# A change to a kernel

A Trainium2 kernel in raw Bass. Each change is traced through the code before it is run; then its result is given, and at the end why.

## The inputs

From the reference program:

~~~python
D_MODEL = 1024
BATCH = 1
SEQ = 256
DEPTH = 4
CHUNK = 64
N_MIXERS = 3
EPS = 1e-6
DSA_HEADS = 16
DSA_HEAD_DIM = D_MODEL // DSA_HEADS
IDX_HEADS = 8
IDX_DIM = 64
TOPK_MAX = 256
Q_BLOCK = CHUNK
DSA_IN = 3 * D_MODEL + IDX_HEADS * IDX_DIM + IDX_DIM + IDX_HEADS
NEG_INF = -1e30
RWKV_HEAD = 64
RWKV_HEADS = D_MODEL // RWKV_HEAD
LORA_DECAY = 64
LORA_A = 64
LORA_GATE = 128
GN_EPS = 64e-5
S5_GROUP = 16
S5_GROUPS = D_MODEL // S5_GROUP
S5_STATE = 64
DT_MIN = 1e-3
DT_MAX = 1e-1
D_FF = 2816
CONV_W = 3
N_A = (DEPTH + 2) // 3
N_B = (DEPTH + 1) // 3
N_C = DEPTH // 3
kernel_name = 'hybrid_dsa_rwkv7_s5_convffn'
~~~

The reference program's inputs, by name, type and shape:

~~~text
x: float32 [1, 256, 1024]
norm_mix: float32 [4, 1024]
norm_ffn: float32 [4, 1024]
dsa_w_in: float32 [2, 1024, 3656]
dsa_q_norm: float32 [2, 64]
dsa_k_norm: float32 [2, 64]
dsa_kidx_norm: float32 [2, 64]
dsa_w_out: float32 [2, 1024, 1024]
rwkv_mu: float32 [1, 6, 1024]
rwkv_w_rkv: float32 [1, 3, 1024, 1024]
rwkv_w0: float32 [1, 1024]
rwkv_w1: float32 [1, 1024, 64]
rwkv_w2: float32 [1, 64, 1024]
rwkv_a0: float32 [1, 1024]
rwkv_a1: float32 [1, 1024, 64]
rwkv_a2: float32 [1, 64, 1024]
rwkv_g1: float32 [1, 1024, 128]
rwkv_g2: float32 [1, 128, 1024]
rwkv_k_k: float32 [1, 1024]
rwkv_k_a: float32 [1, 1024]
rwkv_r_k: float32 [1, 16, 64]
rwkv_ln_g: float32 [1, 1024]
rwkv_ln_b: float32 [1, 1024]
rwkv_w_out: float32 [1, 1024, 1024]
s5_a_re: float32 [1, 64, 64]
s5_a_im: float32 [1, 64, 64]
s5_log_step: float32 [1, 64]
s5_b_re: float32 [1, 64, 64, 16]
s5_b_im: float32 [1, 64, 64, 16]
s5_c_re: float32 [1, 64, 16, 64]
s5_c_im: float32 [1, 64, 16, 64]
s5_d: float32 [1, 1024]
s5_w_glu: float32 [1, 1024, 2048]
s5_b_glu: float32 [1, 2048]
ffn_w_up: float32 [4, 1024, 5632]
ffn_conv_w: float32 [4, 3, 5632]
ffn_conv_b: float32 [4, 5632]
ffn_w_down: float32 [4, 2816, 1024]
~~~

## The kernel

This version passes the check below. Parts that the changes do not touch are left out, as marked.

~~~python
from contextlib import ExitStack
import numpy as np
import concourse.bass as bass
from concourse import mybir
ALU = mybir.AluOpType
ACT = mybir.ActivationFunctionType
AX_X = mybir.AxisListType.X
F32 = mybir.dt.float32
F32R = mybir.dt.float32r
P = 128
D = 1024
T = 256
# ... lines 13 to 23 left out
FC = F // P
# ... lines 25 to 30 left out
ROUND = 6
# ... lines 32 to 68 left out
        self.sem, self.n = sem, 0
# ... lines 70 to 73 left out
class Plan:
# ... lines 75 to 84 left out
    def weights(self, key, dmas=1, split=False):
        if split:
            self.split[key] = len(self.split_tiles)
            self.split_tiles.append(key)
            if key[1] != "v" and key[1:2] + key[3:] != ("down", 2):
# ... lines 90 to 98 left out
def make_plan(layers):
# ... lines 100 to 107 left out
    for L in layers:
# ... lines 109 to 128 left out
        simple([(L, "up", i) for i in range(2 * FC // 2)], split=True)
        for m in range(4):
            for g in range(3):
                plan.weights((L, "down", m, g), split=True)
            for b in range(2):
                plan.fill((L, "down", m, b), DOWN_BANKS[m] + b)
            for g in range(3):
                plan.used[(L, "down", m, g)] = (("down_part", L), 2 * m + g + 1) if g < 2 else \
                    ("bank_full", plan.bank[(L, "down", m, 1)])
    return plan
def trunk(nc, A, out, layers=(0, 1, 2, 3)):
    plan = make_plan(layers)
    ctx = ExitStack()
    with ctx:
        sems = {}
        def sem(*name):
            if name not in sems:
                sems[name] = ctx.enter_context(nc.semaphore("_".join(str(x) for x in name)))
            return sems[name]
# ... lines 148 to 183 left out
        def col(name, i=0, r=0):
            i += PAR[name][0]
            return par[:, i:i + 1] if isinstance(r, int) else par[:, bass.ds(r * ROUND + i, 1)]
        def bank_of(key):
            return banks[plan.bank[key][0]]
        def wait_full(eng, key, more=0):
            b, n = plan.bank[key]
            eng.wait_ge(sem("bank_full", b), more + n)
        per_layer = dict(tap2_done=2 * FC, tap1_done=2 * FC, taps_done=2 * FC, silu_done=FC // 2,
                         inner_ready=FC // 2, inner_rounded=FC // 2, gated_done=FC // 2, down_part=8, scaled=2,
# ... lines 194 to 197 left out
        mlp_names = ("tap2_done", "tap1_done", "taps_done", "silu_done", "inner_ready", "inner_rounded", "gated_done",
                     "down_part", "scaled")
        def since(name, L):
            if name not in per_layer:
                return 0
            earlier = [x for x in layers if x < L and (name in mlp_names or x % 3 == 0)]
            return per_layer[name] * len(earlier)
# ... lines 205 to 207 left out
        hT = slot_view(16, DC, T)
        sq = [slot_view(8, DC, T), slot_view(13, DC, T)]
        def updates(L, ffn=0):
            return 4 * (1 + 2 * layers.index(L) + ffn)
        freed = {}
        for L in layers:
            if L % 3 == 0:
                for i in range(4):
                    freed[(L, "q", i)] = (("q_raw", L), i + 1)
                    freed[(L, "k", i)] = (("k_raw", L), i + 1)
                    freed[(L, "v", i)] = (("v_ready", L), i + 1)
                for i in range(2):
                    freed[(L, "i", i)] = (("qi_ready", L), i + 1)
                freed[(L, "s", 0)] = (("ki_raw", L), 2)
            if L % 3 == 1:
                for i in range(4):
                    for n, s in enumerate("krv"):
                        freed[(L, s, i)] = (("rkv_ready", L), 4 * n + i + 1)
                    freed[(L, "w", i)] = (("wa_ready", L), 2 * i + 2)
                    freed[(L, "a", i)] = (("wa_ready", L), 8 + 2 * i + 2)
                    freed[(L, "g", i)] = (("g_ready", L), i + 1)
                freed[(L, "lora1", 0)] = (("lora_ready", L), 3)
            if L % 3 == 2:
                for m in range(4):
                    freed[(L, "glu", 2 * m)] = (("glu_ready", L), m + 1)
                    freed[(L, "glu", 2 * m + 1)] = (("glu_gate", L), 2 * m + 2)
            else:
                for m in range(4):
                    freed[(L, "o", m)] = (("x_ready",), updates(L) + m + 1)
            for j in range(FC // 2):
                freed[(L, "up", 2 * j)] = (("taps_done", L), 4 * j + 2)
                freed[(L, "up", 2 * j + 1)] = (("taps_done", L), 4 * j + 4)
            for m in range(4):
                for b in range(2):
                    freed[(L, "down", m, b)] = (("x_ready",), updates(L, 1) + m + 1)
        by_fill = {v: k for k, v in plan.bank.items()}
        def wait_free(pe, key):
            b, n = plan.bank[key]
            if n > 1:
                name, value = freed[by_fill[(b, n - 1)]]
                done, offset = signal(name)
                pe.wait_ge(done, value + offset)
        PER_ROUND = ROUND // NSLOT * 16
        def landed(eng, key, r=0):
            _, slot, count = plan.tile[key]
            eng.wait_ge(sem("weights_in", slot), r * PER_ROUND + count)
            return ring[:, slot, :].rearrange("p (k n) -> p k n", n=TILE)
        def wait_used(eng, key, r=0):
            name, at = plan.used[key]
            if name == "bank_full":
                eng.wait_ge(sem("bank_full", at[0]), r + at[1])
            else:
                done, offset = signal(name)
                eng.wait_ge(done, at + offset)
        def wait_half(eng, key, r=0):
            if key in plan.half:
                eng.wait_ge(sem("tile_half"), r * ROUND + plan.half[key])
            elif key[1] == "down":
                wait_full(eng, (key[0], "down", key[2], 0))
            else:
                wait_used(eng, key, r)
        def half_done(key, mm, last_of_first):
            if last_of_first and key in plan.half:
                mm.then_inc(sem("tile_half"), 1)
        def rows_of(key):
            return min(DC, FC - key[3] * DC) if key[1] == "down" else DC
        def split_part(key, b, w):
            n = plan.split[key] % NSPLIT
            k = rows_of(key)
            return w[:, 0:k, b * P:(b + 1) * P], w_high[n][:, b, 0:k, :], w_low[n][:, b, 0:k, :]
        def round_weights(act, key, *blocks, r=0):
            n = plan.split[key]
            w = landed(act, key, r)
            for b in blocks or range(2):
                if n >= NSPLIT:
                    (wait_used if b else wait_half)(act, plan.split_tiles[n - NSPLIT], r)
                raw, high, _ = split_part(key, b, w)
                act.activation(high, raw, ACT.Copy).then_inc(sem("w_rounded", b), 1)
        def rest_of_weights(eng, key, b, r=0):
            n = plan.split[key]
            w = ring[:, plan.tile[key][1], :].rearrange("p (k n) -> p k n", n=TILE)
            raw, high, low = split_part(key, b, w)
            eng.wait_ge(sem("w_rounded", b), r * ROUND + n + 1)
            eng.tensor_tensor(low, raw, high.bitcast(F32), ALU.subtract).then_inc(sem("w_split", b), 1)
        def ahead(split, eng, key, *block, r=0):
            n = plan.split[key] + NSPLIT
            if n < len(plan.split_tiles) and (plan.split_tiles[n][0] == key[0] or plan.split_tiles[n][0] % 3 == 0):
                split(eng, plan.split_tiles[n], *block, r=r)
        def split_weights(pe, key, b, r=0):
            n = plan.split[key]
            pe.wait_ge(sem("w_split", b), r * ROUND + n + 1)
            return w_high[n % NSPLIT][:, b], w_low[n % NSPLIT][:, b]
        def product(pe, out_, lhs, rhs, start, stop):
            pe.matmul(out_, lhs[0], rhs[0], start=start, stop=False, skip_group_check=True)
            pe.matmul(out_, lhs[0], rhs[1], start=False, stop=False, skip_group_check=True)
            return pe.matmul(out_, lhs[1], rhs[0], start=False, stop=stop, skip_group_check=True)
        def norm_squares(act, n):
            for m in range(4):
                if m == (3 if n else 0):
                    act.activation(warm[:, n:n + 1], eps[:, 0:1], ACT.Sqrt)
                act.wait_ge(sem("x_ready"), 4 * n + m + 1)
                square_pair(act, n, m)
        def square_pair(act, n, m):
            act.activation(sq[n % 2][:, 2 * m:2 * m + 2, :], xT[:, 2 * m:2 * m + 2, :],
                           ACT.Square).then_inc(sem("squares"), 1)
        def gain_col(n, c):
            return col("norm_ffn" if n % 2 else "norm_mix", layers[n // 2] * DC + c)
        def round_early(act, n, m):
            if n and m == 3:
                act.activation(warm[:, n:n + 1], eps[:, 0:1], ACT.Sqrt)
            act.wait_ge(sem("x_ready"), 4 * n + m + 1)
            for c in (2 * m, 2 * m + 1):
                act.activation(early_parts[n % 2][0][:, c, :], xT[:, c, :], ACT.Identity,
                               scale=gain_col(n, c)).then_inc(sem("early_rounded"), 1)
            if n:
                square_pair(act, n, m)
        def split_early(dve, n, m):
            first = DC * h_splits(n)
            for c in (2 * m, 2 * m + 1):
                high, low = (x[:, c, :] for x in early_parts[n % 2])
                dve.wait_ge(sem("early_rounded"), first + c + 1)
                dve.scalar_tensor_tensor(out=low, in0=xT[:, c, :], scalar=gain_col(n, c), in1=high.bitcast(F32),
                                         op0=ALU.mult, op1=ALU.subtract).then_inc(sem("early_split"), 1)
        def add_squares(dve, n, m):
            if m == 0:
                return
            total = sq[n % 2][:, 0:2, :]
            dve.wait_ge(sem("squares"), 4 * n + m + 1)
            if m > 1:
                dve.wait_ge(sem("squares_added"), 3 * h_splits(n) + m - 1)
            dve.tensor_tensor(total, total, sq[n % 2][:, 2 * m:2 * m + 2, :], ALU.add).then_inc(sem("squares_added"), 1)
        def early_ready(pe, n, c):
            pe.wait_ge(sem("early_split"), DC * h_splits(n) + c + 1)
            if n and c == MEAN_AT:
                early_mean(pe, n)
        def early_mean(pe, n):
            pe.wait_ge(sem("squares_added"), 3 * (h_splits(n) + 1))
            for i in range(2):
                mm = pe.matmul(banks[7][:, 0:T], mean_all[:, :], sq[n % 2][:, i, :], start=i == 0, stop=i == 1)
            mm.then_inc(sem("mean_square"), 1)
        MEAN_AT = 4
        def norm_mean(pe, n):
            idle_turns(pe, 22)
            for c in range(DC):
                if c % 2 == 0:
                    pe.wait_ge(sem("squares"), 4 * n + c // 2 + 1)
                mm = pe.matmul(banks[7][:, 0:T], mean_all[:, :], sq[n % 2][:, c, :], start=c == 0, stop=c == DC - 1)
            mm.then_inc(sem("mean_square"), 1)
            idle_turns(pe, 30)
        def idle_turns(pe, n):
            for _ in range(n):
                pe.transpose(banks[6][:, 0:P], ident[:, :], ident[:, :])
        def norm_root(act, n):
            act.wait_ge(sem("mean_square"), n + 1)
            act.activation(rstd[:, :], banks[7][:, 0:T], ACT.Sqrt, bias=eps[:, 0:1]).then_inc(sem("root"), 1)
        def norm_scale(dve, n, gain, L, then=lambda c: None):
            dve.wait_ge(sem("root"), n + 1)
            dve.wait_ge(vector_step.sem, vector_step.mark(dve.reciprocal(rstd[:, :], rstd[:, :])))
            for c in range(DC + 1):
                if c < DC:
                    dve.scalar_tensor_tensor(out=hT[:, c, :], in0=xT[:, c, :], scalar=col(gain, L * DC + c),
                                             in1=rstd[:, :], op0=ALU.mult, op1=ALU.mult).then_inc(sem("h_ready"), 1)
                then(c)
                if c and splits_h(n):
                    dve.wait_ge(sem("h_rounded"), DC * h_splits(n) + c)
                    dve.tensor_tensor(x_low[:, c - 1, :], hT[:, c - 1, :], x_high[:, c - 1, :].bitcast(F32),
                                      ALU.subtract).then_inc(sem("h_split"), 1)
        def splits_h(n):
            return n % 2 == 1 or layers[n // 2] % 3 == 0
        def h_splits(n):
            return sum(splits_h(m) for m in range(n))
        def norm_round(act, n, key):
            for c in range(DC):
                wait_h(act, n, c)
                act.activation(x_high[:, c, :], hT[:, c, :], ACT.Copy).then_inc(sem("h_rounded"), 1)
                if c == 0:
                    ahead(round_weights, act, key)
        def norm_index(L, ffn):
            return 2 * layers.index(L) + ffn
        def wait_h(eng, n, c=DC - 1):
            eng.wait_ge(sem("h_ready"), DC * n + c + 1)
        def wait_split_h(pe, n, c=DC - 1):
            pe.wait_ge(sem("h_split"), DC * h_splits(n) + c + 1)
        def project(pe, key, x, ready=None, halfway=None):
            wait_free(pe, key)
            parts = {}
            for k, b in chunks_and_blocks(DC, ready):
                if ready and b == 0:
                    ready(k)
                if halfway and (k, b) == (0, 1):
                    halfway()
                if b not in parts:
                    parts[b] = split_weights(pe, key, b) if key in plan.split else landed(pe, key)
                out_, start, stop = bank_of(key)[:, b * T:(b + 1) * T], k == 0 and (b == 0 or not ready), k == DC - 1
                if key in plan.split:
                    mm = product(pe, out_, (parts[b][0][:, k, :], parts[b][1][:, k, :]), (x[0][:, k, :], x[1][:, k, :]),
                                 start, stop)
                    half_done(key, mm, b == 0 and k == DC - 1)
                else:
                    mm = pe.matmul(out_, parts[b][:, k, b * P:(b + 1) * P], x[:, k, :], start=start, stop=stop,
                                   skip_group_check=True)
            mm.then_inc(sem("bank_full", plan.bank[key][0]), 1)
        def chunks_and_blocks(n, as_ready):
            if as_ready:
                return [(k, b) for k in range(n) for b in range(2)]
            return [(k, b) for b in range(2) for k in range(n)]
        def project_tokens(pe, key, x, halfway):
            wait_free(pe, key)
            split_weights(pe, key, 0)
            split_weights(pe, key, 1)
            n = plan.split[key] % NSPLIT
            for b in range(TT):
                if b:
                    halfway()
                tok = slice(b * P, (b + 1) * P)
                for k in range(DC):
                    mm = product(pe, bank_of(key)[:, b * TILE:(b + 1) * TILE], (x[0][:, k, tok], x[1][:, k, tok]),
                                 (w_high[n][:, :, k, :], w_low[n][:, :, k, :]), k == 0, k == DC - 1)
            mm.then_inc(sem("bank_full", plan.bank[key][0]), 1)
        def add_residual(dve, L, s):
            for m in range(4):
                if m < 3:
                    ahead(rest_of_weights, dve, (L, s, m), 0)
                wait_full(dve, (L, s, m))
                pair = xT[:, 2 * m:2 * m + 2, :]
                dve.tensor_tensor(pair, pair, bank_of((L, s, m))[:, :].rearrange("p (a b) -> p a b", a=2),
                                  ALU.add).then_inc(sem("x_ready"), 1)
                dve.wait_ge(sem("x_ready"), updates(L) + m + 1)
                split_early(dve, norm_index(L, 1), m)
                add_squares(dve, norm_index(L, 1), m)
            ahead(rest_of_weights, dve, (L, s, 3), 0)
        def add_down(dve, L):
            for m in range(4):
# ... lines 441 to 446 stand in the diff
                    wait_full(dve, (L, "down", m, b))
                pair = xT[:, 2 * m:2 * m + 2, :]
                sums = psum[:, DOWN_BANKS[m]:DOWN_BANKS[m] + 2, :]
                if m < 3:
                    vector_step.mark(dve.tensor_tensor(pair, pair, sums[:, :, T:2 * T], ALU.add))
                    dve.wait_ge(vector_step.sem, vector_step.n)
                dve.tensor_tensor(pair, pair, sums[:, :, 0:T], ALU.add).then_inc(sem("x_ready"), 1)
                if before_dsa(L):
                    dve.wait_ge(sem("x_ready"), updates(L, 1) + m + 1)
                    split_early(dve, norm_index(L, 1) + 1, m)
                    add_squares(dve, norm_index(L, 1) + 1, m)
            ahead(rest_of_weights, dve, (L, "down", 3, 2), 0)
        def wait_slot(sp, key, r=0):
            n = plan.tile[key][0] - NSLOT
            if n >= 0:
                old = plan.tiles[n]
                if old in plan.split:
                    for b in range(2):
                        sp.wait_ge(sem("w_split", b), r * ROUND + plan.split[old] + 1)
                else:
                    wait_used(sp, old)
        def send(sp, key, pieces, r=0):
            slot = plan.tile[key][1]
            wait_slot(sp, key, r)
            dst = ring[:, slot, :].rearrange("p (k n) -> p k n", n=TILE)
            for place, src in pieces(dst):
                sp.dma_start(place, src).then_inc(sem("weights_in", slot), 16)
        def rows(w, c0, k0=0, kn=DC, cn=TILE):
            v = w.rearrange("(k p) n -> p k n", p=P)
            cols = slice(c0, c0 + cn) if isinstance(c0, int) else bass.ds(c0, cn)
            return v[:, k0:k0 + kn, cols]
        def send_plain(sp, key, w, c0):
            send(sp, key, lambda dst: [(dst, rows(w, c0))])
        def send_dsa(sp, L):
            w = A["dsa_w_in"][L // 3]
            for i in range(2):
                send_plain(sp, (L, "i", i), w, 3 * D + i * TILE)
            c = 3 * D + IDX_HEADS * HALF
            send(sp, (L, "s", 0), lambda dst: [(dst[:, :, 0:HALF], rows(w, c, cn=HALF)),
                                               (dst[:, :, HALF:P], rows(w, c, cn=HALF)),
                                               (dst[:, :, P:P + IDX_HEADS], rows(w, c + HALF, cn=IDX_HEADS))])
            for s in "kqv":
                for i in range(4):
                    send_plain(sp, (L, s, i), w, "qkv".index(s) * D + i * TILE)
            for i in range(4):
                send_plain(sp, (L, "o", i), A["dsa_w_out"][L // 3], i * TILE)
        UP_TILES = FC
        LOOPED = UP_TILES // ROUND - 1
        REST = ROUND * (LOOPED + 1)
        def send_mlp(sp, L):
            up, down = A["ffn_w_up"][L], A["ffn_w_down"][L]
            def up_tile(k, r=0):
                c0 = k % 2 * F + k // 2 * TILE
                send(sp, (L, "up", k), lambda dst: [(dst, rows(up, c0 + r * (ROUND // 2 * TILE)))], r)
            for k in range(ROUND):
                up_tile(k)
            with sp.Fori(0, LOOPED) as r:
                for k in range(ROUND, 2 * ROUND):
                    up_tile(k, r)
            for k in range(REST, UP_TILES):
                up_tile(k)
            for m in range(4):
                for g in range(3):
                    kn = rows_of((L, "down", m, g))
                    send(sp, (L, "down", m, g),
                         lambda dst: [(dst[:, 0:kn, :], rows(down, m * TILE, g * DC, kn))])
        conv = work[:, 9:11, :].rearrange("p a b -> p (a b)")[:, 0:3 * 1024].rearrange(
            "p (j h c t) -> p j h c t", j=3, h=2, c=2)
        gated = work[:, 10:12, :].rearrange("p a b -> p (a b)")[:, 1024:2560].rearrange(
            "p (j c t) -> p j c t", j=3, c=2)
        def over_up_tiles(eng, pair):
            for j in range(ROUND // 2):
                pair(j, 0)
            with eng.Fori(0, LOOPED) as r:
                for j in range(ROUND // 2, ROUND):
                    pair(j, r)
            for j in range(REST // 2, UP_TILES // 2):
                pair(j, 0)
        PJ = ROUND // 2
        def before_s5(L):
            return L + 1 in layers and (L + 1) % 3 == 2
        def before_dsa(L):
            return L + 1 in layers and (L + 1) % 3 == 0
        def mlp_pe(pe, L):
            n = norm_index(L, 1)
            early = early_parts[1]
            def pair(j, r):
                for h in range(2):
                    key = (L, "up", 2 * j + h)
                    if j >= PJ:
                        name, value = freed[(L, "up", 2 * j + h - ROUND)]
                        done, offset = signal(name)
                        pe.wait_ge(done, r * (4 * PJ) + (value + offset))
# ... lines 540 to 545 left out
                        if first and b == 0:
                            early_ready(pe, n, c) if j == 0 else wait_split_h(pe, n, c)
                        if b not in parts:
                            parts[b] = split_weights(pe, key, b, r)
                        mm = product(pe, banks[bank][:, b * T:(b + 1) * T], (parts[b][0][:, c, :], parts[b][1][:, c, :]),
                                     (high[:, c, :], low[:, c, :]), c == 0 and (b == 0 or not first), c == DC - 1)
                        half_done(key, mm, b == 0 and c == DC - 1)
                    mm.then_inc(sem("bank_full", bank), 1)
                if before_s5(L) and j == UP_TILES // 2 - 2:
                    s5_turn_a(pe)
                if before_s5(L) and j == UP_TILES // 2 - 1:
                    s5_turn_c(pe)
            over_up_tiles(pe, pair)
            for m in range(4):
                for g in range(3):
                    if m == 0:
                        pe.wait_ge(sem("inner_ready"), min(4 * (g + 1), FC // 2) + since("inner_ready", L))
                    kn = rows_of((L, "down", m, g))
                    for b in range(2):
                        key = (L, "down", m, b)
                        bank = plan.bank[key][0]
                        if g == 0:
                            wait_free(pe, key)
                        high, low = split_weights(pe, (L, "down", m, g), b)
                        for k in range(kn):
                            c = g * DC + k
                            first, last = g == 0 and k == 0, g == 2 and k == kn - 1
                            if m < 3:
                                pe.matmul(banks[bank][:, :], high[:, k, :], inner[:, :, c, :], start=first, stop=False,
                                          skip_group_check=True)
                                mm = pe.matmul(banks[bank][:, 0:T], low[:, k, :], inner_high[:, c, :], start=False,
                                               stop=last, skip_group_check=True)
                            else:
                                mm = product(pe, banks[bank][:, 0:T], (high[:, k, :], low[:, k, :]),
                                             (inner_high[:, c, :], inner_low[:, c, :]), first, last)
                        half_done((L, "down", m, g), mm, b == 0)
                        if g == 2:
                            mm.then_inc(sem("bank_full", bank), 1)
                    if g < 2:
                        mm.then_inc(sem("down_part"), 1)
        def mlp_act(act, L):
            def round_inner(j, r):
                act.wait_ge(sem("gated_done"), r * PJ + (j + 1 + since("gated_done", L)))
                act.activation(inner_high[:, at(2 * j, r), :], gated[:, j % 3], ACT.Copy).then_inc(sem("inner_rounded"), 1)
            def pair(j, r):
                if j == 0:
                    ahead(round_weights, act, (L, "up", 1))
                for h in range(2):
                    key = (L, "up", 2 * j + h)
                    if j:
                        ahead(round_weights, act, key, 0, r=r)
                        wait_full(act, key, r)
                    else:
                        act.wait_ge(sem("scaled"), h + 1 + since("scaled", L))
                    for b in range(2):
                        c = h * FC + 2 * j + b
                        act.activation(conv[:, j % 3, h, b, :], bank_of(key)[:, b * T:(b + 1) * T], ACT.Identity,
                                       bias=col("ffn_conv_b", c + L * 2 * FC, r),
                                       scale=col("ffn_conv_w", c + (L * 3 + 2) * 2 * FC, r)).then_inc(sem("tap2_done"), 1)
                    if j:
                        ahead(round_weights, act, key, 1, r=r)
                act.wait_ge(sem("taps_done"), r * (4 * PJ) + (4 * j + 2 + since("taps_done", L)))
                act.activation(conv[:, j % 3, 0], conv[:, j % 3, 0], ACT.Silu).then_inc(sem("silu_done"), 1)
                if j:
                    round_inner(j - 1, r)
            over_up_tiles(act, pair)
            round_inner(UP_TILES // 2 - 1, 0)
            for m in range(4):
                for g in range(3):
                    if (m, g) != (3, 2):
                        ahead(round_weights, act, (L, "down", m, g))
                    if before_s5(L):
                        s5_exponentials(act, 3 * m + g)
                if before_dsa(L):
                    round_early(act, norm_index(L, 1) + 1, m)
            ahead(round_weights, act, (L, "down", 3, 2))
        def at(c, r, n=2):
            return slice(c, c + n) if isinstance(r, int) else bass.ds(r * ROUND + c, n)
        def mlp_pool(pool, L):
            def rest_of_inner(j, r):
# ... lines 626 to 634 stand in the diff
                    s5_load(pool, L + 1, j)
            over_up_tiles(pool, pair)
# ... lines 637 to 643 stand in the diff
            dve.tensor_tensor(pair if out_ is None else out_, pair, rstd[:, :].unsqueeze(1).to_broadcast([P, 2, T]),
                              ALU.mult).then_inc(done, 1)
        def mlp_dve(dve, L):
            def pair(j, r):
                if before_s5(L) and j == UP_TILES // 2 - 1:
                    dve.wait_ge(sem("params_turned"), 1)
                    dve.tensor_copy(small(A_RE, 2), banks[6][:, 0:2 * S5_H]).then_inc(sem("a_ready"), 1)
                if j == 0:
                    for h in range(2):
                        scale_bank(dve, (L, "up", h), sem("scaled"))
                    ahead(rest_of_weights, dve, (L, "up", 1), 0)
                for h in range(2):
                    if j:
                        ahead(rest_of_weights, dve, (L, "up", 2 * j + h), 0, r=r)
                    bank = bank_of((L, "up", 2 * j + h))
                    for tap in (1, 0):
                        for b in range(2):
                            c = h * FC + 2 * j + b
                            lag = 2 - tap
                            if tap == 1:
                                dve.wait_ge(sem("tap2_done"), r * (4 * PJ) + (4 * j + 2 * h + 2 + since("tap2_done", L)))
                                done = sem("tap1_done")
                            else:
                                dve.wait_ge(sem("tap1_done"), r * (4 * PJ) + (4 * j + 2 * h + b + 1 + since("tap1_done", L)))
                                done = sem("taps_done")
                            row = conv[:, j % 3, h, b, lag:T]
                            dve.scalar_tensor_tensor(
# ... lines 671 to 682 stand in the diff
        v_tok = slot_view(2, TT, D)
        qiT = work[:, 3, 0:1024].rearrange("p (c t) -> p c t", t=T)
        kiT = work[:, 3, 1024:1280]
        ki_sq = work[:, 3, 1280:1536]
        ki_rs = work[:, 3, 1536:1792]
        rs_k = work[:, 12, :].rearrange("p (b n) -> p b n", b=4)
        qk_sq = work[:, 4, 0:1024].rearrange("p (b n) -> p b n", b=2)
        relu = [work[:, 4, 1024:2048].rearrange("p (h k) -> p h k", h=IDX_HEADS),
                work[:, 5, :].rearrange("p (h k) -> p h k", h=IDX_HEADS)]
        score = [work[:, 6, 0:128], work[:, 6, 256:512]]
        bias = [work[:, 6, 512:640], work[:, 6, 768:1024]]
        top8 = work[:, 6, 1024:1032]
        w_idx = work[:, 6, 1040:1056]
        row_max = work[:, 6, 1056:1088]
        neg_max = work[:, 6, 1088:1120]
        row_sum = work[:, 6, 1120:1152]
        recip = work[:, 6, 1152:1184]
        q_scale = work[:, 6, 1184:1216]
        qk_gain = work[:, 6, 1216:1217]
        att = work[:, 16, :].rearrange("p (b n) -> p b n", b=2)
        prob = work[:, 11, :].rearrange("p (b n) -> p b n", b=2)
        x_parts = (x_high, x_low)
        HG = 4
        GROUPS = DSA_HEADS // HG
        UNIT = [(0, 0), (0, 1), (1, 0), (1, 1), (0, 2), (0, 3), (1, 2), (1, 3)]
        NU = len(UNIT)
        VALUE_BANK = (6, 7, 2, 3)
        def unit(u):
            qt, g = UNIT[u]
            return qt, g, qt + 1
        def before(u):
            return sum(unit(x)[2] for x in range(u))
        def probT(u):
            qt, g, _ = unit(u)
            at = g % 2 * 1024
            return work[:, 13 + g // 2, at:at + 1024] if qt else work[:, 9, g * 512:(g + 1) * 512]
        def q_cols(u):
            qt, g, _ = unit(u)
            at = (g * TT + qt) * HG
            return slice(at, at + HG)
        def unit_cols4(u):
            return slice(u * HG, (u + 1) * HG)
        def order(i):
            return 2 * (i % 2) + i // 2
        IDX_ORDER = [0, 2, 4, 6, 1, 3, 5, 7]
        LOGITS = ((0, 4, 2, 0), (1, 2, 4, 0), (1, 2, 2, 2))
        def heads(x, h):
            return x[HALF * (h % 2):HALF * (h % 2) + HALF, h // 2, :]
        def dsa_pe(pe, L):
            n = norm_index(L, 0)
            def logits(part):
                qt, per, first, skip = LOGITS[part]
                kw = (qt + 1) * P
                if part == 0:
                    pe.wait_ge(sem("ki_ready"), 1 + since("ki_ready", L))
                    pe.wait_ge(sem("qi_ready"), 2 + since("qi_ready", L))
                if part == 2:
                    pe.wait_ge(sem("relu_done"), 2 + since("relu_done", L))
                for i in range(per):
                    for odd in range(2):
                        h = IDX_ORDER[skip + i + 4 * odd]
                        mm = pe.matmul(banks[first + odd][:, i * kw:(i + 1) * kw],
                                       heads(qiT, h)[:, qt * P:(qt + 1) * P],
                                       kiT[HALF * odd:HALF * odd + HALF, 0:kw], start=True, stop=True)
                mm.then_inc(sem("logits"), 1)
            def k_mean(i):
                pe.wait_ge(sem("k_raw"), i + 1 + since("k_raw", L))
                if i >= 2:
                    pe.wait_ge(sem("k_root"), i - 1 + since("k_root", L))
                pe.matmul(banks[6 + i % 2][:, :], mean_head[:, :], qk_sq[:, i % 2, :], start=True,
                          stop=True).then_inc(sem("k_mean"), 1)
            def q_sum(g):
                pe.wait_ge(sem("q_raw"), g + 1 + since("q_raw", L))
                if g == 0:
                    pe.wait_ge(sem("k_root"), 4 + since("k_root", L))
                if g == 2:
                    pe.wait_ge(sem("q_root"), 1 + since("q_root", L))
                sq_ = qk_sq[:, g % 2, :].rearrange("p (c t) -> p c t", c=2)
                for qt in range(TT):
                    at = (g * TT + qt) * HG
# ... lines 763 to 864 left out
        def dsa_act(act, L):
# ... lines 866 to 869 left out
            def evict_k(i):
                key = (L, "k", i)
                ahead(round_weights, act, key, 0)
                wait_full(act, key)
                ahead(round_weights, act, key, 1)
# ... lines 875 to 879 left out
            def evict_q(g):
                key = (L, "q", g)
                ahead(round_weights, act, key, 0)
                wait_full(act, key)
                ahead(round_weights, act, key, 1)
# ... lines 885 to 895 left out
            def evict_v(i):
                key = (L, "v", i)
                ahead(round_weights, act, key, 0)
                wait_full(act, key)
                ahead(round_weights, act, key, 1)
# ... lines 901 to 925 left out
            ahead(round_weights, act, (L, "i", 1))
# ... lines 927 to 976 left out
        def round_out(act, L):
            for m in range(4):
                if m < 3:
                    ahead(round_weights, act, (L, "o", m))
                round_early(act, norm_index(L, 1), m)
            ahead(round_weights, act, (L, "o", 3))
        def dsa_dve(dve, L):
# ... lines 984 to 1036 left out
            def split(s, i):
                ahead(rest_of_weights, dve, (L, s, i), 0)
# ... lines 1039 to 1092 left out
        def dsa_pool(pool, L):
            def split(s, i):
                ahead(rest_of_weights, pool, (L, s, i), 1)
# ... lines 1096 to 1423 left out
        def rwkv_act(act, L):
# ... lines 1425 to 1540 left out
            for q in range(4):
                pair = slice(2 * q, 2 * q + 2)
                act.wait_ge(sem("gated"), q + 1)
                act.activation(x_high[:, pair, :], y_gated[:, pair, :], ACT.Copy).then_inc(sem("y_rounded"), 1)
            round_out(act, L)
        def rwkv_pool(pool, L):
# ... lines 1547 to 1565 left out
            for i in range(NSPLIT):
                for b in range(2):
                    rest_of_weights(pool, (L, "o", i), b)
            for m in range(4):
                ahead(rest_of_weights, pool, (L, "o", m), 1)
        def rwkv_dve(dve, L):
# ... lines 1572 to 1729 left out
            def normalised(q):
# ... lines 1731 to 1735 left out
                dve.tensor_tensor(y_gated[:, pair, :], y_gated[:, pair, :], bonus[:, pair, :], ALU.add).then_inc(sem("gated"), 1)
# ... lines 1737 to 1747 left out
            dve.wait_ge(sem("w_split", 0), plan.split[(L, "o", 1)] + 1)
# ... lines 1749 to 1810 left out
        def s5_pool(pool, L):
# ... lines 1812 to 1818 left out
            for i in range(NSPLIT):
                if i == 1:
                    pool.wait_ge(sem("x_state"), 4)
                rest_of_weights(pool, (L, "glu", i), 1)
            for i in range(8):
                ahead(rest_of_weights, pool, (L, "glu", i), 1)
# ... lines 1825 to 1843 left out
        def s5_act(act, L):
# ... lines 1845 to 1891 left out
            for m in range(4):
                ahead(round_weights, act, (L, "glu", 2 * m))
# ... lines 1894 to 1898 left out
                if m < 3:
                    ahead(round_weights, act, (L, "glu", 2 * m + 1))
                round_early(act, norm_index(L, 1), m)
            ahead(round_weights, act, (L, "glu", 7))
# ... lines 1903 to 2117 left out
        def s5_dve(dve, L):
# ... lines 2119 to 2200 left out
            for i in range(NSPLIT):
                rest_of_weights(dve, (L, "glu", i), 0)
# ... lines 2203 to 2215 left out
            for m in range(4):
                ahead(rest_of_weights, dve, (L, "glu", 2 * m), 0)
# ... lines 2218 to 2232 left out
                if m < 3:
                    ahead(rest_of_weights, dve, (L, "glu", 2 * m + 1), 0)
# ... lines 2235 to 2237 left out
            ahead(rest_of_weights, dve, (L, "glu", 7), 0)
        x_tok = slot_view(0, TT, D)
        par_rows = slot_view(1, PAR_BLOCKS, P)
        def start_splits(split, eng, i, *block):
            key = plan.tiles[i]
            if key[0] % 3 == 0:
                split(eng, key, *block)
# ... lines 2245 to 2350 left out
        def load_dve(dve):
# ... lines 2352 to 2357 left out
            start_splits(rest_of_weights, dve, 0, 0)
# ... lines 2359 to 2388 left out
        def start_dve(dve):
            start_splits(rest_of_weights, dve, 0, 1)
            for m in range(4):
                split_early(dve, 0, m)
            start_splits(rest_of_weights, dve, 1, 0)
        def queries(dve, L):
            def then(c):
                if c == 3:
                    ahead(rest_of_weights, dve, (L, "i", 0), 0)
# ... lines 2398 to 2402 left out
        def second_pair(dve, L):
            def then(c):
                if c == 2:
                    ahead(rest_of_weights, dve, (L, "up", 0), 0)
# ... lines 2407 to 2416 left out
        def _(pool):
# ... lines 2418 to 2421 left out
            pool.wait_ge(sem("w_split", 1), 1)
            start_splits(rest_of_weights, pool, 1, 1)
# ... lines 2424 to 2429 left out
        def _(act):
# ... lines 2431 to 2433 left out
            for L in layers:
# ... lines 2435 to 2444 left out
                norm_round(act, norm_index(L, 1), (L, "up", 0))
# ... lines 2446 to 2489 left out
~~~

## The check

Each version is built for the chip and then run in the instruction-level simulator with its race detector on. The run must end, and the outputs must be finite and agree with the reference within bounds. A version can fail by a data race, a semaphore race, a deadlock, NaN or inf, wrong values, a read of memory that it has not written, or a refusal by the build. The simulator fills memory that was never written with NaN and refuses most reads of bytes that still belong to an earlier tile.

## Change 1, to the kernel above

~~~diff
--- before.py
+++ after.py
@@ -441,6 +441,8 @@
                 for g in range(3):
                     if (m, g) != (3, 2):
                         ahead(rest_of_weights, dve, (L, "down", m, g), 0)
+                        if not before_s5(L):
+                            ahead(rest_of_weights, dve, (L, "down", m, g), 1)
                     if before_s5(L) and 3 * m + g < LAST_PART:
                         s5_tables(dve, 3 * m + g)
                 for b in range(2):
@@ -626,9 +628,18 @@
                 pool.wait_ge(sem("inner_rounded"), r * PJ + (j + 1 + since("inner_rounded", L)))
                 pool.tensor_tensor(inner_low[:, at(2 * j, r), :], gated[:, j % 3],
                                    inner_high[:, at(2 * j, r), :].bitcast(F32), ALU.subtract).then_inc(sem("inner_ready"), 1)
+            def gate(j, r):
+                pool.wait_ge(sem("silu_done"), r * PJ + (j + 1 + since("silu_done", L)))
+                pool.wait_ge(sem("taps_done"), r * (4 * PJ) + (4 * j + 4 + since("taps_done", L)))
+                if j >= 3:
+                    pool.wait_ge(sem("inner_ready"), r * PJ + (j - 2 + since("inner_ready", L)))
+                pool.tensor_tensor(gated[:, j % 3], conv[:, j % 3, 0], conv[:, j % 3, 1],
+                                   ALU.mult).then_inc(sem("gated_done"), 1)
             def pair(j, r):
-                for h in range(2):
-                    ahead(rest_of_weights, pool, (L, "up", 2 * j + h), 1, r=r)
+                if j == 0:
+                    for h in range(2):
+                        ahead(rest_of_weights, pool, (L, "up", h), 1, r=r)
+                gate(j, r)
                 if j:
                     rest_of_inner(j - 1, r)
                 if before_s5(L) and j < PJ:
@@ -637,7 +648,8 @@
             rest_of_inner(UP_TILES // 2 - 1, 0)
             for m in range(4):
                 for g in range(3):
-                    ahead(rest_of_weights, pool, (L, "down", m, g), 1)
+                    if before_s5(L) or (m, g) == (3, 2):
+                        ahead(rest_of_weights, pool, (L, "down", m, g), 1)
         def scale_bank(dve, key, done, out_=None):
             wait_full(dve, key)
             pair = bank_of(key)[:, :].rearrange("p (a b) -> p a b", a=2)
@@ -671,12 +683,8 @@
                                 out=row, in0=bank[:, b * T:(b + 1) * T - lag],
                                 scalar=col("ffn_conv_w", c + (L * 3 + tap) * 2 * FC, r),
                                 in1=row, op0=ALU.mult, op1=ALU.add).then_inc(done, 1)
-                dve.wait_ge(sem("silu_done"), r * PJ + (j + 1 + since("silu_done", L)))
-                dve.wait_ge(sem("taps_done"), r * (4 * PJ) + (4 * j + 4 + since("taps_done", L)))
-                if j >= 3:
-                    dve.wait_ge(sem("inner_ready"), r * PJ + (j - 2 + since("inner_ready", L)))
-                dve.tensor_tensor(gated[:, j % 3], conv[:, j % 3, 0], conv[:, j % 3, 1],
-                                  ALU.mult).then_inc(sem("gated_done"), 1)
+                    if j:
+                        ahead(rest_of_weights, dve, (L, "up", 2 * j + h), 1, r=r)
             over_up_tiles(dve, pair)
             add_down(dve, L)
         qT, kT = slot_view(0, DC, T), slot_view(1, DC, T)
~~~

### Trace

Step 1. The hunks in order.
- `add_down`: DVE now also calls `ahead(rest_of_weights, dve, (L, "down", m, g), 1)` when `not before_s5(L)`. This touches `w_low` block 1, `w_rounded[1]` and `w_split[1]`.
- `mlp_pool`: a new `gate(j, r)` waits `silu_done`, `taps_done` and `inner_ready`, writes `gated[:, j % 3]` from `conv`, and increments `gated_done`. Pool's block-1 splits of up tiles shrink to `j == 0`.
- Pool's down loop: block-1 splits run only if `before_s5(L)` or at (3, 2).
- `mlp_dve`: the gate and its three waits go. After the taps of each h, for j > 0, DVE splits block 1 of the tile ahead.

Step 2. Is the gate legal on Pool? `gated` and `conv` are views of `work`, which DVE, ACT and Pool already address. `rest_of_inner` on Pool already reads `gated`, and neither view is PSUM. A two-input multiply on Pool is ordinary, so it is legal.

Step 3. Does the moved gate keep its order? The removed block carried `silu_done`, `taps_done` at 4j+4 and `inner_ready` at j-2, and all three move along unchanged.
- j=0: waits silu 1 and taps 4, then writes gated 0.
- j=1: waits silu 2 and taps 8.
- j=3, r=0: `inner_ready` >= 1, incremented by `rest_of_inner(0)` on Pool in pair 1. That call followed `inner_rounded` 1, so ACT's read of slot 0 is also finished.
- Last pair, j=10 if FC=22: silu 11, taps 44, inner_ready 8.
These waits order the slot reuse.

Step 4. Can ACT overwrite `conv[:, j % 3]` while Pool's gate still reads it? ACT writes that slot again in pair j+3. Before that, pair j+2 ran `round_inner(j + 1)`, which waits for `gated_done` j+2, and only Pool increments that semaphore now. Gate j+1 has therefore completed, and gate j's increment is among those counted. DVE's taps on the slot follow ACT's `tap2_done`. The wait in `round_inner` closes this.

Step 5. Could Pool and ACT wait on each other? In pair j ACT increments `silu_done` before it waits on `gated_done` for j-1. Pool issues gate j, which needs silu j+1, and then `rest_of_inner(j - 1)`, which needs `inner_rounded` j. ACT provides that after silu j, and it needs only gate j-1, already done. There is no cycle.

Step 6. Could DVE's added splits block? In pair 1, h=0, DVE waits `w_rounded[1]` for tile up 4 (NSPLIT is taken as 2: `ahead` over o0..o3 must reach up 0 and up 1). ACT rounds that block after `wait_full` of up 2 and its taps, in the line `ahead(round_weights, act, key, 1, r=r)`. That needs PE to finish up 2, whose splits came earlier. In `add_down`, the split from (m, 2) needs PE to finish group m, which needs no update from DVE for that m. No cycle shows.

Step 7. Who increments `w_split[1]`, and in what order? `rest_of_weights` ends with `.then_inc(sem("w_split", b), 1)`, and PE waits by count: `pe.wait_ge(sem("w_split", b), r * ROUND + n + 1)`. The count names a tile only if increments arrive in tile order. Before the change, every block-1 split in the MLP was Pool's. Let X be the value once up 0 and up 1 are split.
- Pool, j=0: up 2 makes X+1, up 3 makes X+2.
- DVE, j=1, h=0: up 4 should make X+3.
- PE waits X+1 for up 2, X+2 for up 3 and X+3 for up 4.
Question: does anything put Pool's increment for up 3 before DVE's for up 4?

Step 8. Following DVE's side back. Its split of up 4 waits `w_rounded[1]` for up 4. ACT reaches that rounding after `wait_used` on up 2, which is `bank_full` of up 2. PE's up 2 needs `w_split[1]` at X+1 only, which is Pool's split of up 2. The tap waits before it, `tap2_done` 4j+2h+2 = 6 and `tap1_done`, depend on up 2's bank, not on up 3. ACT's earlier roundings of up 3 come before Pool's split of up 3, not after. ACT's first wait on Pool's gate, `round_inner(0)`, sits at the end of pair 1, after the rounding of up 4. DVE itself waits on no Pool semaphore here. So no printed chain leads from Pool's up 3 to DVE's up 4.

Step 9. Consequence. If Pool is slow on up 3, DVE's increment for up 4 raises the count from X+1 to X+2. PE's wait for up 3 is then met while `w_low` block 1 of up 3 is still being written. The engines run independently and synchronize only through semaphores, as the Trainium skill's architecture page states. Pool very probably finishes early, since PE's whole pass over up 2 lies between, but that is only timing. Either increment can meet the wait.

Step 10. Do other hand-overs of this semaphore carry an ordering wait? The start has `pool.wait_ge(sem("w_split", 1), 1)` before Pool takes over from DVE, and for `w_split[0]` the RWKV code has `dve.wait_ge(sem("w_split", 0), plan.split[(L, "o", 1)] + 1)`. The new hand-over at up 3 to up 4 has no such line.

Step 11. Remaining hand-overs, briefly. With `before_s5(L)`, DVE splits down (0, 1) from the last up tile, and Pool then splits (0, 2). Pool's last gate waits only for the taps, which precede that DVE split, and ACT's rounding of (0, 2) needs only PE's part (0, 0). This is unordered too. With `before_dsa(L)`, DVE splits the next layer's first tile from (3, 1) and Pool the second from (3, 2), again with no wait between them on printed lines.

Step 12. Weighing. The gate move is sound in data, legality and progress. The moved weight splits give `w_split[1]` two incrementing engines in one counted sequence, first at up 3 and up 4 of the first MLP. The missing order is in the code on every schedule, while a real early read of `w_low` needs an unlucky one. The race detector is therefore expected to report a semaphore race before any wrong value appears.

Verdict before the run: it fails with a semaphore race (chance of passing: 7 in 100).

### Result

The version failed with a semaphore race.

~~~text
SemaphoreRace: DVE (I-16310) increments semaphore 108:w_split_1 from 22 to 23 and is not ordered after SP (I-19415)'s wait for it >= 22, which can be met by Pool (I-915) (incremented it to 22) and also by this update: on hardware the wait may pass after either.
~~~

## Trying a fix

Steps 7 to 9 found it: Pool's increment to 22 is likely up 3's split, DVE's to 23 up 4's, and SP's wait for 22 frees up 3's slot. DVE must first wait for Pool. Step 11's two hand-overs back to Pool need the mirrored wait.

~~~diff
--- before.py
+++ after.py
@@ -649,4 +649,8 @@
             for m in range(4):
                 for g in range(3):
+                    if before_s5(L) and (m, g) == (0, 0):
+                        pool.wait_ge(sem("w_split", 1), plan.split[(L, "down", 0, 1)] + 1)
+                    if before_dsa(L) and (m, g) == (3, 2):
+                        pool.wait_ge(sem("w_split", 1), plan.split[(L, "down", 3, 1)] + NSPLIT + 1)
                     if before_s5(L) or (m, g) == (3, 2):
                         ahead(rest_of_weights, pool, (L, "down", m, g), 1)
@@ -685,4 +689,6 @@
                                 in1=row, op0=ALU.mult, op1=ALU.add).then_inc(done, 1)
                     if j:
+                        if (j, h) == (1, 0):
+                            dve.wait_ge(sem("w_split", 1), plan.split[(L, "up", 3)] + 1)
                         ahead(rest_of_weights, dve, (L, "up", 2 * j + h), 1, r=r)
             over_up_tiles(dve, pair)
~~~

Each change of engine on `w_split[1]` inside the MLP now follows the last increment of the other engine, so every count names one tile. Pool's split of up 3 needs only ACT's rounding in pair 0, and the DVE splits that Pool awaits need nothing later from Pool, so no cycle appears. The `before_dsa` guard keeps the last wait reachable. Left-out code that also splits block 1, or an address overlap with the moved gate, is the remaining risk. Chance of passing: 86 in 100.

The patched version passed the check.

The run confirms that the patched program passes; it was not run on a chip. The `j == 1` wait cures the reported fault, but no run tested the Pool waits separately. "Step 11's two hand-overs back to Pool need the mirrored wait" holds, on the printed lines, only for `before_s5(L)`; left-out S5 code could order that one too. For `before_dsa(L)`, `round_early` at m = 3 already supplies the order, so that wait is redundant. DVE's split of up 4 may no longer overlap Pool's of up 3.

## Why change 1 failed

The message reports an increment that is not ordered after a wait which it could also meet. Such an increment is safe when it is ordered after that wait, or after the increments which that wait counted; here it was ordered after neither. Before the change, Pool alone split block 1 in the MLP, and its program order protected the count.

A chip can be harmed too (not run): with Pool late, SP could refill the ring slot that Pool still reads.

The trace in hindsight. Right, and for the right cause. Steps 7 and 8 decided it. Step 11 is false on `before_dsa(L)`: printed lines do order that hand-over, because ACT's `round_early` at m = 3 waits for the `x_ready` that DVE posts after its split from (3, 1), and only then does ACT round the tile that Pool splits from (3, 2). Step 11 also says that Pool's last gate waits only for the taps; as step 3 lists, it waits for `silu_done` and `inner_ready` too, though neither orders the `before_s5(L)` hand-over. The trace illustrated the fault with PE's wait; the message names SP's, which the trace did not examine.

Step 6 inferred NSPLIT as 2 from the calls, and the message's counts fit that. The message does not name step 11's other hand-overs. The patched version's pass agrees with steps 2 to 6 on the gate.

To carry over. When a change hands part of one counted semaphore's increments to a second engine, check at each hand-over that the new engine's increment is ordered after the old engine's last count, or after every wait for that count or a lower one that it could also meet, by a wait or by a chain already there, and list every waiter on it, DMA slot reuse included.
